# A change to a kernel

A Trainium2 kernel in Tile. Each change is traced through the code before it is run; then its result is given, and at the end why.

## The inputs

From the reference program:

~~~python
D_MODEL = 1024
BATCH = 1
SEQ = 512
DEPTH = 2
DEC_BATCH = 8
DEC_SEQ = 1
PAST_LEN = 4096
PAGE_SIZE = 128
N_MIXERS = 2
N_GDN = (DEPTH + 1) // 2
N_SSD = DEPTH // 2
CONV_W = 4
CHUNK = 64
GDN_HEADS = 8
GDN_DK = 128
GDN_DV = 128
GDN_QK = GDN_HEADS * GDN_DK
GDN_VD = GDN_HEADS * GDN_DV
GDN_CONV_DIM = 2 * GDN_QK + GDN_VD
GDN_IN = GDN_CONV_DIM + GDN_VD + 2 * GDN_HEADS
SSD_INNER = 2 * D_MODEL
SSD_HEADDIM = 64
SSD_HEADS = SSD_INNER // SSD_HEADDIM
SSD_GROUPS = 4
SSD_STATE = 128
SSD_HPG = SSD_HEADS // SSD_GROUPS
SSD_CONV_DIM = SSD_INNER + 2 * SSD_GROUPS * SSD_STATE
SSD_IN = SSD_INNER + SSD_CONV_DIM + SSD_HEADS
D_FF = 2816
FFN_CONV_W = 3
DN_ALPHA = (2 * DEPTH) ** 0.25
DN_BETA = (8 * DEPTH) ** -0.25
LN_EPS = 1e-5
RMS_EPS = 1e-6
kernel_name = "hybrid_gdn_mamba2_convffn_deepnorm_step"
~~~

## The kernel

This version passes the check below. Parts that the changes do not touch are left out, as marked.

~~~python
from contextlib import ExitStack
import numpy as np
import concourse.bass as bass
import concourse.tile as tile
from concourse import mybir
from concourse._compat import with_exitstack
F32 = mybir.dt.float32
F32R = mybir.dt.float32r
I32 = mybir.dt.int32
AF = mybir.ActivationFunctionType
ALU = mybir.AluOpType
AX = mybir.AxisListType
PSUM = bass.MemoryType.PSUM
DRAM = bass.MemoryType.DRAM
P = 128
D = 1024
KD = D // P
S = 512
B = 8
T = S + B
HT = T // 2
C = 4
H = 8
DEPTH = 2
ND = 8
NN = 1
NA = 4
NB = 12
GF = 4
SF = 6
HU = 9
HS = 3
NU = 5
DS = 3
NS = 5
KB = 3
FF = 2816
KF = FF // P
SH = 32
G = 4
KI = 16
ALPHA = (2 * DEPTH) ** 0.25
LN_EPS = 1e-5
RMS_EPS = 1e-6
PC = {}
# ... lines 46 to 53 left out
NPC = _n
NROW = 8 + 8 + 32 + 32
SORD = []
# ... lines 57 to 61 left out
SCONV = [x for x in SORD if x[0] != "z"]
def _bc(ap, dims):
    return ap.to_broadcast(dims)
class Net:
    def __init__(self, ctx, tc, a):
        self.tc, self.nc, self.a, self.ctx = tc, tc.nc, a, ctx
        nc = self.nc
        pool = lambda name, bufs=1, **k: ctx.enter_context(tc.tile_pool(name=name, bufs=bufs, **k))
# ... lines 70 to 82 left out
    def consts(self):
        nc, a, p = self.nc, self.a, self.const
        cn = p.tile([P, 7, P], F32, name="cn")
        nc.sync.dma_start(out=cn, in_=a["consts"])
        self.ident, self.U, self.ones, self.m16, self.bs16, self.bd16, self.last = (cn[:, i, :] for i in range(7))
        self.par = p.tile([P, NPC], F32, name="par")
        nc.sync.dma_start(out=self.par, in_=a["par"])
        self.mean = p.tile([P, P], F32, name="mean")
        nc.vector.memset(self.mean, 1.0 / D)
    def pcol(self, name, i):
        o = PC[name][0] + i
        return self.par[:, o:o + 1]
    SA = {"kt", "vt", "qt", "kqk", "cb", "bt", "xtk", "sst", "tok", "gcum", "scum", "slast", "str"}
    SC = {"w", "st", "drms", "yd", "mean"}
    SD = {"dks", "vnt", "o", "ot", "yo", "var"}
    SY = {"w", "st"}
    SX = {"xt", "z", "xz", "z64", "x64", "u", "wt"}
    def unit_bank(self):
        self.nb += 1
        if not self.scan and self.nb % 3 == 1:
            return self.pss.tile([P, 512], F32, tag="X", name="psl", bufs=1)[:, :HT]
        return self.psl.tile([P, HT], F32, tag="l", name="psl")
    def sp(self, name):
        if not self.scan and name in self.SA:
            self.na += 1
            return self.pss.tile([P, 512], F32, tag="AY"[self.na % 2], name=name, bufs=1)
        tag = "Y" if self.scanodd and name in self.SY else "A" if name in self.SA else "C" if name in self.SC else "D" if name in self.SD else "X" if name in self.SX and self.odd else "Y" if self.scanodd and name in self.SY else "B"
        return self.pss.tile([P, 512], F32, tag=tag, name=name, bufs=1)
# ... lines 111 to 134 left out
    def _unit(self, name, m, halves, nk, k0=0, chunk=None, tag=""):
        parts = []
        for k in range(k0, nk, 8):
            n = min(8, nk - k)
            if chunk is None:
                self.chunks.append(("w_" + name, m, k, n, len(self.units)))
                parts.append((len(self.chunks) - 1, 0, k, n))
            else:
                parts.append((len(self.chunks) - 1, chunk, k, n))
        self.units.append((name + tag, m, halves, parts))
    def _tail(self, name, nk, nsplit):
        for m in range(8 - nsplit):
            self._unit(name, m, (0, 1), nk)
        for h in (0, 1):
            for m in range(8 - nsplit, 8):
                self._unit(name, m, (h,), nk)
# ... lines 151 to 164 left out
    def _up(self, l):
        n = f"up{l}"
        for m in range(HU):
            self._unit(n, m, (0,), 8)
        for m in range(5):
            self._unit(n, m, (1,), 8)
        for m in range(KF):
            if m > 0 and m + 4 < KF:
                self._unit(n, m + 4, (1,) if m + 4 < HU else (0, 1), 8)
            self._unit(n, KF + m, (0, 1), 8)
    def lo_pool(self, i):
        name, _, halves, _ = self.units[i]
        return name in ("gin", "sin") and len(halves) == 2 and (name == "gin" or i % 4 != 3)
    def prep(self):
# ... lines 179 to 181 left out
        with self.tc.high_priority():
            raw = self.wp.tile([P, 8, P], F32, tag="raw", name="raw", bufs=2)
            nc.sync.dma_start(out=raw.rearrange("p k m -> p (k m)")[:, :kn * mw], in_=self.a[name][m][:, k0 * mw:(k0 + kn) * mw])
            raw = raw.rearrange("p k m -> p (k m)")[:, :kn * mw].rearrange("p (k m) -> p k m", m=mw)
            hi = self.wp.tile([P, 8, P], F32R, tag="hi", name="hi")
            lo = self.wp.tile([P, 8, P], F32R, tag="lo", name="lo")
            eng = nc.gpsimd if self.lo_pool(i) else nc.vector
            step = 8 if name in ("w_gin", "w_sin") else 4
            for k in range(0, kn, step):
                ks = slice(k, min(k + step, kn))
                nc.scalar.copy(out=hi[:, ks, :mw], in_=raw[:, ks, :])
                eng.tensor_tensor(out=lo[:, ks, :mw], in0=raw[:, ks, :], in1=hi[:, ks, :mw].bitcast(F32), op=ALU.subtract)
        self.ready[self.prepped] = (hi, lo)
        self.prepped += 1
    def unit(self, evac):
# ... lines 197 to 200 left out
        ps = {h: self.unit_bank() for h in halves}
        first, last = parts[0][2], parts[-1][2] + parts[-1][3] - 1
        for c, b0, k0, kn in parts:
            while self.prepped < min(c + 3, len(self.chunks)):
                self.prep()
            hi, lo = self.ready[c]
# ... lines 207 to 218 left out
    def next_name(self):
        return self.units[self.upos][0]
    def new_x(self):
        XH, XL = self.XH, self.XL
        self.src = lambda k: (XH[:, k, :], XL[:, k, :])
    def load_x(self):
        nc = self.nc
        self.prep()
        self.XH = self.big.tile([P, KD, T], F32R, name="XH")
        self.XL = self.big.tile([P, KD, T], F32R, name="XL")
        self.new_x()
        with self.tc.tile_pool(name="x0", bufs=8) as p:
            for k in range(KD):
                with self.tc.high_priority():
                    xt = p.tile([P, T], F32, tag="xf", name="xf")
                    nc.sync.dma_start(out=xt, in_=self.a["xT"][:, k, :])
                    nc.scalar.copy(out=self.XH[:, k, :], in_=xt)
                    nc.vector.tensor_tensor(out=self.XL[:, k, :], in0=xt, in1=self.XH[:, k, :].bitcast(F32), op=ALU.subtract)
        self.xd = self.a["xT"]
    def split(self, xf, hi, lo, eng=None):
        nc = self.nc
        nc.scalar.copy(out=hi, in_=xf)
        (eng or nc.gpsimd).tensor_tensor(out=lo, in0=xf, in1=hi.bitcast(F32), op=ALU.subtract)
    def ln_begin(self, pool, R, idx):
        self.R = R
        self.lnp = pool
        self.lni = idx
        self.lnacc = self.lnp.tile([P, T], F32, tag="lnacc", name="lnacc", bufs=1)
        self.lnshift, self.lnsq = (pool.tile([P, T], F32, tag=n, name=n, bufs=1) for n in ("lnshift", "lnsq"))
        self.lnrows = ([], [])
        self.xd_new = None if idx != 1 else self.dram.tile([P, KD, T], F32, tag=f"xd{idx}", name="xd")
    def new_xr(self):
        if self.lni % 2:
            return self.lnp.tile([P, HT], F32, tag="xr", name="xr", bufs=4)
        return self.up.tile([P, 3 + T], F32, tag="u", name="xr")[:, :HT]
    def ln_add(self, xr, out, m, h, ps):
        self.nc.sync.dma_start(out=xr, in_=self.xd[:, m, h * HT:h * HT + HT])
        self.nc.vector.scalar_tensor_tensor(out=out, in0=xr, scalar=ALPHA, in1=ps, op0=ALU.mult, op1=ALU.add)
    def ln_evac(self, name, m, h, ps):
# ... lines 258 to 261 left out
        shifted = len(rows) >= NS
        tt = lambda eng, o, x, y, op: eng.tensor_tensor(out=o, in0=x, in1=y, op=op)
        if name[-1] == "b" and (m, h) not in self.spilled:
            with self.tc.high_priority():
                tt(nc.vector, r, r, ps, ALU.add)
            if shifted:
                tt(nc.vector, r, r, shift, ALU.subtract)
        else:
            xr = self.new_xr()
            if name[-1] == "b":
# ... lines 272 to 274 left out
                if shifted:
                    tt(nc.vector, r, r, shift, ALU.subtract)
            else:
                if self.lni % 2:
# ... lines 279 to 281 left out
                if shifted:
                    nc.vector.scalar_tensor_tensor(out=xr, in0=xr, scalar=ALPHA, in1=shift, op0=ALU.mult, op1=ALU.subtract)
                    tt(nc.vector, r, xr, ps, ALU.add)
                else:
# ... lines 286 to 294 left out
        if n == NS:
            nc.gpsimd.tensor_tensor(out=acc, in0=acc, in1=r, op=ALU.add)
            pm = self.ln_mean("mean", acc)
            nc.scalar.activation(out=shift, in_=pm, func=AF.Identity, scale=float(KD / NS))
            for i, k in enumerate(rows):
                d = self.R[:, k, hs]
                (nc.vector if i % 2 else nc.gpsimd).tensor_tensor(out=d, in0=d, in1=shift, op=ALU.subtract)
                self.ln_square(k, hs, i == 0)
        elif n == KD:
# ... lines 304 to 306 left out
    def ln_mean(self, name, *xs):
        ps = self.sp(name)[:, :HT]
        for i, x in enumerate(xs):
            self.nc.tensor.matmul(out=ps, lhsT=self.mean, rhs=x, start=i == 0, stop=i == len(xs) - 1)
        return ps
    def ln_square(self, row, hs, first):
        nc = self.nc
        acc = self.lnsq[:, hs]
        sq = acc if first else self.lnp.tile([P, HT], F32, tag="sq", name="sq", bufs=2)
        nc.scalar.activation(out=sq, in_=self.R[:, row, hs], func=AF.Square)
        if not first:
            nc.gpsimd.tensor_tensor(out=acc, in0=acc, in1=sq, op=ALU.add)
    def ln_half(self, h, row):
# ... lines 320 to 322 left out
        rstd = self.lnp.tile([P, HT], F32, tag="rstd", name="rstd", bufs=1)
        sq = self.lnp.tile([P, HT], F32, tag="sq", name="sq", bufs=2)
# ... lines 325 to 327 left out
        with self.tc.high_priority():
            nc.scalar.activation(out=rstd, in_=pm, func=AF.Square)
            pc = self.lnp.tile([P, HT], F32, tag="sq", name="pc", bufs=2)
            nc.scalar.copy(out=pc, in_=pm)
            nc.vector.scalar_tensor_tensor(out=rstd, in0=pv, scalar=LN_EPS, in1=rstd, op0=ALU.add, op1=ALU.subtract)
            nc.vector.reciprocal(out=rstd, in_=rstd)
            nc.scalar.activation(out=rstd, in_=rstd, func=AF.Sqrt)
        for m in range(KD):
            if m in (3, 4, 5, 6, 7):
                nc.gpsimd.tensor_tensor(out=R[:, m, hs], in0=R[:, m, hs], in1=pc, op=ALU.subtract)
            else:
                nc.vector.tensor_tensor(out=R[:, m, hs], in0=R[:, m, hs], in1=pm, op=ALU.subtract)
        for m in range(KD):
            x = R[:, m, hs]
            g, b = self.pcol("lng", i * KD + m), self.pcol("lnb", i * KD + m)
            if last:
# ... lines 344 to 346 left out
                else:
                    nc.scalar.activation(out=x, in_=x, func=AF.Identity, bias=b, scale=g)
                if m in (1, 3, 5, 7):
                    f0 = max([k + 1 for k in (1, 3, 5, 7) if k < m], default=0)
                    nc.sync.dma_start(out=self.a["o_y"][:, f0:m + 1, hs], in_=R[:, f0:m + 1, hs])
            else:
                nc.vector.scalar_tensor_tensor(out=x, in0=x, scalar=g, in1=rstd, op0=ALU.mult, op1=ALU.mult)
                hi, lo = self.XH[:, m, hs], self.XL[:, m, hs]
                nc.scalar.activation(out=hi, in_=x, func=AF.Identity, bias=b)
                nc.vector.scalar_tensor_tensor(out=lo, in0=x, scalar=b, in1=hi.bitcast(F32), op0=ALU.add, op1=ALU.subtract)
                if i == 1:
                    nc.scalar.activation(out=x, in_=x, func=AF.Identity, bias=b)
                    nc.sync.dma_start(out=self.xd_new[:, m, hs], in_=x)
        if h == 1 and not last:
            self.xd = self.xd_new
            self.new_x()
    def conv(self, u, y, w, wname, bname, i, pre):
        nc = self.nc
        nc.scalar.activation(out=y, in_=u[:, w - 1:w - 1 + T], func=AF.Identity,
                             bias=self.pcol(bname, i), scale=self.pcol(wname, i * w + w - 1))
        for j in range(w - 2, -1, -1):
            nc.vector.scalar_tensor_tensor(out=y[:, :S], in0=u[:, j:j + S], scalar=self.pcol(wname, i * w + j),
                                           in1=y[:, :S], op0=ALU.mult, op1=ALU.add)
        nc.vector.tensor_tensor(out=y[:, S:], in0=y[:, S:], in1=pre, op=ALU.add)
    def first_half(self, w, key, ps, keep):
        nc = self.nc
        if keep:
            u = self.new_u(w)
            nc.scalar.copy(out=u[:, w - 1:w - 1 + HT], in_=ps)
        else:
            t = self.up.tile([P, HT], F32, tag="uh", name="uh", bufs=2)
            nc.scalar.copy(out=t, in_=ps)
            u = self.dram.tile([P, HT], F32, tag="u%s%d" % key, name="ud")
            nc.sync.dma_start(out=u, in_=t)
        self.us[key] = u, keep
    def second_half(self, w, key, ps):
        nc = self.nc
        u, keep = self.us.pop(key)
        if not keep:
            d, u = u, self.new_u(w)
            nc.sync.dma_start(out=u[:, w - 1:w - 1 + HT], in_=d)
        nc.scalar.copy(out=u[:, w - 1 + HT:w - 1 + T], in_=ps)
        return u
    def new_u(self, w):
        u = self.up.tile([P, 3 + T], F32, tag="u", name="u")
        self.nc.gpsimd.memset(u[:, :w - 1], 0.0)
        return u
    def ffn(self, l):
        nc, tc, a = self.nc, self.tc, self.a
        W = 3
        with tc.tile_pool(name=f"ffn{l}", bufs=1) as fp:
            fh = fp.tile([P, KF, T], F32R, name="fh")
            fl = fp.tile([P, KF, T], F32R, name="fl")
            with tc.tile_pool(name=f"up{l}", bufs=1) as p:
                pre, cout = self.conv_setup(p, a["fcache"][:, l], KF, W, "fcw", l * KF)
                ss = {}
                def evac(name, m, h, ps):
                    hs = slice(h * HT, h * HT + HT)
                    if m < KF:
                        if h == 0:
                            self.first_half(W, (name, m), ps, m < NU or m >= HU)
                        else:
                            u = self.second_half(W, (name, m), ps)
                            s = p.tile([P, T], F32, tag="s", name="s", bufs=5)
# ... lines 411 to 419 left out
                    else:
                        m -= KF
                        f = p.tile([P, HT], F32, tag="f", name="f", bufs=3)
# ... lines 423 to 429 left out
            with tc.tile_pool(name=f"lnf{l}", bufs=1) as lp:
                self.ln_begin(lp, lp.tile([P, KD, T], F32, name="R"), 2 * l + 1)
                while self.upos < len(self.units) and self.next_name() == f"down{l}":
                    self.unit(self.ln_evac)
    def conv_setup(self, p, cache_in, n, w, wname, w0):
        nc = self.nc
        pre = p.tile([P, n, B], F32, name="pre")
        cout = p.tile([P, n, w - 1 + B], F32, name="cout")
        with self.tc.tile_pool(name="cset", bufs=1) as q:
            cache = q.tile([P, n, w - 1, B], F32, name="cache")
# ... lines 440 to 442 left out
            tmp = q.tile([P, n, B], F32, name="pretmp")
# ... lines 444 to 448 left out
    def transpose(self, out, in_, n=P):
        self.nc.tensor.transpose(out=out, in_=in_, identity=self.ident[:n, :n])
    def softplus(self, pool, z, n, tag):
        nc = self.nc
        t = {k: pool.tile([P, n], F32, tag=tag + k, name=tag + k) for k in "ewqr"}
        e, w, q, r = (t[k] for k in "ewqr")
        nc.vector.scalar_tensor_tensor(out=w, in0=z, scalar=-1.0, in1=z, op0=ALU.mult, op1=ALU.min)
        nc.scalar.activation(out=e, in_=w, func=AF.Exp)
        nc.vector.tensor_scalar(out=w, in0=e, scalar1=2.0, scalar2=None, op0=ALU.add)
        nc.vector.reciprocal(out=w, in_=w)
# ... lines 459 to 464 left out
        nc.vector.tensor_tensor(out=r, in0=r, in1=w, op=ALU.mult)
        nc.vector.scalar_tensor_tensor(out=r, in0=z, scalar=0.0, in1=r, op0=ALU.max, op1=ALU.add)
        return r
    def rsqrt_small(self, pool, x, y, n, tag):
        nc = self.nc
        t = pool.tile([P, n], F32, tag=tag, name=tag, bufs=2)
        nc.vector.tensor_scalar(out=y.bitcast(I32), in0=x.bitcast(I32), scalar1=-0.5, scalar2=float(0x5F3759DF),
                                op0=ALU.mult, op1=ALU.add)
        for _ in range(3):
            nc.vector.tensor_tensor(out=t, in0=x, in1=y, op=ALU.mult)
            nc.vector.scalar_tensor_tensor(out=t, in0=t, scalar=-0.5, in1=y, op0=ALU.mult, op1=ALU.mult)
            nc.vector.scalar_tensor_tensor(out=y, in0=t, scalar=1.5, in1=y, op0=ALU.add, op1=ALU.mult)
    def rsqrt(self, out, ps, eps):
        nc = self.nc
        nc.vector.tensor_scalar(out=out, in0=ps, scalar1=eps, scalar2=None, op0=ALU.add)
        nc.vector.reciprocal(out=out, in_=out)
        nc.scalar.activation(out=out, in_=out, func=AF.Sqrt)
    def tokens(self, pool, raw, name):
        nc = self.nc
        tk = pool.tile([P, C + 1, 64], F32, name=name)
        nc.vector.memset(tk[:, C, :], 0.0)
        ps = self.sp("tok")
        for c in range(C):
            self.transpose(ps[:, c * 64:c * 64 + 64], raw[:, c * P:(c + 1) * P], 64)
        self.transpose(ps[:B, C * 64:C * 64 + 64], raw[:, S:T], 64)
        nc.scalar.copy(out=tk[:, :C, :], in_=ps[:, :C * 64].rearrange("p (c f) -> p c f", f=64))
        nc.scalar.copy(out=tk[:B, C, :], in_=ps[:B, C * 64:C * 64 + 64])
        return tk
    def gdn(self):
        nc, tc, a = self.nc, self.tc, self.a
        W = 4
        with tc.tile_pool(name="gdnr", bufs=1) as rp:
            R = self.R = rp.tile([P, KD, T], F32, name="R")
            pre, cout = self.conv_setup(rp, a["gcache"], 24, W, "gcw", 0)
            self.Xi = rp.tile([P, C, 16], F32, name="Xi")
            nc.sync.dma_start(out=self.Xi, in_=a["xinit"])
            with tc.tile_pool(name="gates", bufs=1) as p:
                self.gdn_gates(rp, p)
            with tc.tile_pool(name="gdn", bufs=1) as p:
                self.Z = [p.tile([P, C, n], F32, name=f"Z{n}") for n in (P, 32)]
                nc.gpsimd.memset(self.Z[0], 0.0)
                us, st = {}, {}
                def evac(name, m, h, ps):
                    if m >= 24:
                        z = self.up.tile([P, HT], F32, tag="uh", name="z", bufs=2)
# ... lines 510 to 520 left out
                    if h == 1:
                        hd, j = divmod(m, 3)
                        if j == 0:
                            st["kq", hd] = p.tile([P, 2, T], F32, tag="kq", name="kq", bufs=3)
# ... lines 525 to 527 left out
                        else:
                            y = st["v", hd] = p.tile([P, T], F32, tag="v", name="v", bufs=2)
# ... lines 530 to 555 left out
                for h in range(H - NN, H):
                    self.gdn_norm(p, h, xs.pop(0))
                for h in range(max(H - ND, 0), H):
                    self.unit(evac)
                nc.sync.dma_start(out=a["o_gconv"], in_=cout)
                self.scan = False
                def first(name, m, h, ps):
                    r = R[:, m, h * HT:h * HT + HT]
                    xr = self.up.tile([P, HT], F32, tag="uh", name="xr", bufs=2)
                    nc.scalar.copy(out=r, in_=ps)
                    nc.sync.dma_start(out=xr, in_=self.xd[:, m, h * HT:h * HT + HT])
                    nc.vector.scalar_tensor_tensor(out=r, in0=xr, scalar=ALPHA, in1=r, op0=ALU.mult, op1=ALU.add)
# ... lines 568 to 574 left out
            with tc.tile_pool(name="lng", bufs=1) as lp:
# ... lines 576 to 578 left out
    def gate_rows(self, q):
        nc = self.nc
        rows = q.tile([P, NROW], F32, name="rows")
        nc.sync.dma_start(out=rows, in_=self.a["rows"].partition_broadcast(P))
        raw = self.up.tile([P, 3 + T], F32, tag="u", name="raw")[:64]
        return raw, rows
    def gdn_gates(self, p, q):
        nc = self.nc
        self.dec = p.tile([P, C, H], F32, name="gdec")
        self.egl = p.tile([P, C, H], F32, name="egl")
        self.beta = p.tile([P, C + 1, H], F32, name="beta")
        self.eg = p.tile([P, C, H], F32, name="eg")
        gc = p.tile([P, C * H], F32, name="gc")
        self.gcum = gc.rearrange("p (c h) -> p c h", h=H)
        self.ngc = p.tile([P, C, H], F32, name="ngc")
        self.dbeta = p.tile([P, H, B], F32, name="dbeta")
        self.deg = self.keep.tile([P, H, B], F32, tag="k1", name="deg")
        self.qd2 = p.tile([P, H, B], F32, name="qd2")
        self.ud = p.tile([P, H, B], F32, name="ud")
        self.kqv = p.tile([P, H, 3, B], F32, name="kqv")
        self.vn = self.keep.tile([P, H, B], F32, tag="k0", name="vn")
        raw, rows = self.gate_rows(q)
        def evac(name, m, h, ps):
            nc.scalar.copy(out=raw[:, h * HT:h * HT + HT], in_=ps[:64])
        self.unit(evac)
        self.gdn_gates2(q, raw, rows, gc)
    def gdn_gates2(self, p, raw, rows, gc):
        nc = self.nc
        tk = self.tokens(p, raw, "gtk")
        NB = (C + 1) * H
        beta = self.beta
        nc.scalar.activation(out=beta, in_=tk[:, :, 0:H], func=AF.Exp, scale=-1.0)
        nc.vector.tensor_scalar(out=beta, in0=beta, scalar1=1.0, scalar2=None, op0=ALU.add)
        nc.vector.reciprocal(out=beta, in_=beta)
        z = p.tile([P, C + 1, H], F32, name="gz")
        nc.vector.tensor_tensor(out=z, in0=tk[:, :, 32:32 + H], in1=_bc(rows[:, None, 0:H], [P, C + 1, H]), op=ALU.add)
        sp = self.softplus(p, z.rearrange("p c h -> p (c h)"), NB, "gsp").rearrange("p (c h) -> p c h", h=H)
        ea = p.tile([P, H], F32, name="gea")
        nc.scalar.activation(out=ea, in_=rows[:, H:2 * H], func=AF.Exp)
        g = p.tile([P, C + 1, H], F32, name="gg")
        nc.vector.scalar_tensor_tensor(out=g, in0=sp, scalar=-1.0, in1=_bc(ea[:, None, :], [P, C + 1, H]),
                                       op0=ALU.mult, op1=ALU.mult)
        ps = self.sp("gcum")
        nc.tensor.matmul(out=ps[:, :C * H], lhsT=self.U, rhs=g[:, :C, :].rearrange("p c h -> p (c h)"), start=True, stop=True)
        nc.vector.tensor_copy(out=gc, in_=ps[:, :C * H])
        nc.vector.tensor_scalar(out=self.ngc.rearrange("p c h -> p (c h)"), in0=gc, scalar1=-1.0, scalar2=None, op0=ALU.mult)
        self.transpose(ps[:C * H, P:2 * P], self.ngc.rearrange("p c h -> p (c h)"))
        gr = p.tile([C * H, P], F32, name="gr")
        nc.vector.tensor_copy(out=gr, in_=ps[:C * H, P:2 * P])
        self.gd = self.dram.tile([H, C, P], F32, name="gd")
        for c in range(C):
            nc.sync.dma_start(out=self.gd[:, c, :], in_=gr[c * H:(c + 1) * H, :])
        glast = p.tile([P, C, H], F32, name="glast")
        nc.tensor.matmul(out=ps[:, 2 * P:2 * P + C * H], lhsT=self.last, rhs=gc, start=True, stop=True)
        nc.vector.tensor_copy(out=glast.rearrange("p c h -> p (c h)"), in_=ps[:, 2 * P:2 * P + C * H])
        nc.vector.tensor_tensor(out=self.dec, in0=glast, in1=self.gcum, op=ALU.subtract)
        nc.scalar.activation(out=self.dec, in_=self.dec, func=AF.Exp)
        nc.scalar.activation(out=self.egl, in_=glast, func=AF.Exp)
        nc.scalar.activation(out=self.eg, in_=self.gcum, func=AF.Exp)
        dd = p.tile([B, 2, H], F32, name="gdd")
        nc.vector.tensor_copy(out=dd[:, 0, :], in_=beta[:B, C, :])
        nc.scalar.activation(out=dd[:, 1, :], in_=g[:B, C, :], func=AF.Exp)
        ddd = self.dram.tile([B, 2, H], F32, name="ddd")
        nc.sync.dma_start(out=ddd, in_=dd)
        db = p.tile([P, B, 2, H], F32, name="gdb")
# ... lines 644 to 646 left out
    def gdn_decays(self, p, h):
        nc = self.nc
        both = p.tile([P, 2, C, P], F32, tag="gbc", name="gbc", bufs=4)
        qe, gbc = both[:, 0], both[:, 1]
        nc.sync.dma_start(out=qe, in_=self.gd[h].rearrange("c t -> (c t)").partition_broadcast(P))
        for c in range(C):
            nc.vector.tensor_scalar(out=gbc[:, c, :], in0=qe[:, c, :], scalar1=self.gcum[:, c, h:h + 1], scalar2=0.0,
                                    op0=ALU.add, op1=ALU.max)
        nc.scalar.activation(out=both, in_=both, func=AF.Exp, scale=-1.0)
        return gbc, qe
    def gdn_head(self, p, h, kq, v, decays):
        nc = self.nc
        E, qe = decays
        M = p.tile([P, C, P], F32, tag="M", name="M", bufs=3)
        ps4 = lambda n: self.sp(n).rearrange("p (c k) -> p c k", k=P)
# ... lines 662 to 665 left out
        ss = p.tile([P, C], F32, tag="ss", name="ss", bufs=2)
        Kd = p.tile([P, C, P], F32, tag="Kd", name="Kd", bufs=4)
        for c in range(C):
            nc.scalar.activation(out=Kd[:, c, :], in_=kt[:, c, :], func=AF.Square, accum_out=ss[:, c:c + 1])
        for c in range(C):
            nc.scalar.mul(out=Kd[:, c, :], in_=kt[:, c, :], mul=self.dec[:, c, h:h + 1])
        nc.vector.tensor_scalar(out=ss, in0=ss, scalar1=1e-6, scalar2=None, op0=ALU.add)
        nb = p.tile([P, C], F32, tag="nb", name="nb", bufs=2)
# ... lines 674 to 676 left out
        Kc = p.tile([P, C - 1, P], F32, tag="Kc", name="Kc", bufs=3)
        nc.vector.tensor_tensor(out=Kc, in0=kt[:, 1:, :], in1=_bc(self.eg[:, 1:, h:h + 1], [P, C - 1, P]), op=ALU.mult)
        for half in range(2):
            ps = self.sp("kqk").rearrange("p (c n) -> p c n", c=2)
            for j in range(2):
                c = 2 * half + j
                nc.tensor.matmul(out=ps[:, j, :], lhsT=kq[:, 0, cs(c)], rhs=kq[:, :, cs(c)], start=True, stop=True)
            hc = slice(2 * half, 2 * half + 2)
            nc.vector.tensor_tensor(out=M[:, hc, :], in0=E[:, hc, :], in1=ps[:, :, :P], op=ALU.mult)
            nc.vector.tensor_tensor(out=E[:, hc, :], in0=E[:, hc, :], in1=ps[:, :, P:], op=ALU.mult)
        nc.gpsimd.tensor_tensor(out=E, in0=E, in1=_bc(self.U[:, None, :], [P, C, P]), op=ALU.mult)
        Xe = p.tile([P, C, P], F32, tag="Xe", name="Xe", bufs=1)
        nc.gpsimd.tensor_tensor(out=Xe, in0=M, in1=_bc(self.bs16[:, None, :], [P, C, P]), op=ALU.mult)
        Ac = p.tile([P, C, 16], F32, tag="Ac", name="Ac", bufs=1)
# ... lines 691 to 693 left out
        Ad = self.dram.tile([8, 16, C, 16], F32, tag=f"Ad{h}", name="Ad")
        nc.sync.dma_start(out=Ad.rearrange("b i c j -> (b i) c j"), in_=Ac)
        Dt = p.tile([P, 1041], F32, tag="D", name="D", bufs=1)
        D = Dt[:, :1024].rearrange("p (i c j) -> p i c j", c=C, j=16)
# ... lines 698 to 700 left out
        rk = p.tile([P, C], F32, tag="rk", name="rk", bufs=2)
# ... lines 702 to 706 left out
        sq = p.tile([P, C], F32, tag="sq", name="sq", bufs=4)
# ... lines 708 to 712 left out
        Vc = p.tile([P, C, P], F32, tag="Vc", name="Vc", bufs=3)
        for c in range(C):
            nc.scalar.mul(out=Vc[:, c, :], in_=vt[:, c, :], mul=rk[:, c:c + 1])
        nc.gpsimd.tensor_tensor(out=qe, in0=kq[:, 1, :S].rearrange("p (c t) -> p c t", t=P), in1=qe, op=ALU.mult)
        X16 = p.tile([P, C, 16], F32, tag="X16", name="X16", bufs=2)
        nc.gpsimd.tensor_copy(out=X16, in_=self.Xi)
        tmp = p.tile([P, 2, C, 16], F32, tag="Xtmp", name="Xtmp", bufs=2)
        pairs = D.rearrange("p (a t) c j -> p a t c j", t=2)
        link = Dt[:, 1:1041].rearrange("p (a r) -> p a r", r=130)[:, :, :64].rearrange("p a (c j) -> p a c j", j=16)[:, :, :, 0]
        fill = p.tile([P, 8, C, 16], F32, tag="Xe", name="fill", bufs=1)
# ... lines 723 to 732 left out
        X = p.tile([P, C, P], F32, tag="X", name="X", bufs=2)
# ... lines 734 to 738 left out
        XT = p.tile([P, C, P], F32, tag="XT", name="XT", bufs=2)
        nc.scalar.copy(out=XT, in_=xp)
        Z = self.Z[0]
# ... lines 742 to 744 left out
        ps = self.sp("z")[:, :C * 64].rearrange("p (c k) -> p c k", k=64)
# ... lines 746 to 749 left out
        ps = self.sp("xz").rearrange("p (t c k) -> p t c k", t=2, k=64)
# ... lines 751 to 757 left out
        Z = self.Z[1]
        halves = [(slice(b, b + 32), slice(b + 32, b + 64)) for b in (0, 64)]
        ps = self.sp("z")[:, :C * 32].rearrange("p (c k) -> p c k", k=32)
# ... lines 761 to 765 left out
        ps = self.sp("xz")[:, :2 * C * 32].rearrange("p (t c k) -> p t c k", t=2, k=32)
# ... lines 767 to 776 left out
        ps = self.sp("z64")[:, :C * 64].rearrange("p (c k) -> p c k", k=64)
        for c in range(C):
            nc.tensor.matmul(out=ps[64:, c, :], lhsT=M[:64, c, 64:], rhs=X[:64, c, :64], start=True, stop=True)
        Z = p.tile([P, C, 64], F32, tag="Z64", name="Z64", bufs=1)
        nc.scalar.copy(out=Z[64:], in_=ps[64:])
        ps = self.sp("x64")[:, :C * 64].rearrange("p (c k) -> p c k", k=64)
# ... lines 783 to 785 left out
        uo = p.tile([P, C, P], F32, tag="uo", name="uo", bufs=3)
        ps = ps4("u")
# ... lines 788 to 790 left out
        WT = p.tile([P, C - 1, P], F32, tag="WT", name="WT", bufs=3)
        ps = ps4("wt")
# ... lines 793 to 796 left out
        su = p.tile([P, C], F32, tag="su", name="su", bufs=4)
        return dict(h=h, Kd=Kd, WT=WT, QK=E, qe=qe, uo=uo, su=su, sq=sq, S=None)
    def gdn_chunk(self, p, c, x):
        nc = self.nc
# ... lines 801 to 805 left out
        ps = self.sp("st")[:, :P]
        nc.tensor.matmul(out=ps, lhsT=x["Kd"][:, c, :], rhs=w, start=True, stop=True)
        Sn = p.tile([P, P], F32, tag="Sn", name="Sn", bufs=3)
# ... lines 809 to 812 left out
        ps = self.sp("o")[:, :P]
        if c:
            nc.tensor.matmul(out=ps, lhsT=x["qe"][:, c, :], rhs=St, start=True, stop=False)
        nc.tensor.matmul(out=ps, lhsT=x["QK"][:, c, :], rhs=w, start=c == 0, stop=True)
        nc.scalar.copy(out=x["uo"][:, c, :], in_=ps)
# ... lines 818 to 821 left out
    def gdn_norm(self, p, h, x):
        nc = self.nc
        t = p.tile([P, C], F32, tag="nt", name="nt", bufs=2)
        f = p.tile([P, C], F32, tag="nf", name="nf", bufs=2)
# ... lines 826 to 830 left out
        ps = self.sp("ot").rearrange("p (c k) -> p c k", k=P)
        for c in range(C):
            self.transpose(ps[:, c, :], uo[:, c, :])
        z = self.R[:, h, :S]
        nc.scalar.mul(out=z, in_=ps.rearrange("p c k -> p (c k)"), mul=self.pcol("gnw", 0))
    def gdn_decode(self, p, h):
        nc = self.nc
        HB = B // 2
        kqv = self.kqv[:, h]
        k, q, vd = (kqv[:, t, :] for t in range(3))
        pr = p.tile([P, 2, B], F32, tag="pr", name="pr", bufs=2)
# ... lines 842 to 844 left out
        ps = self.sp("dks")
        nc.tensor.matmul(out=ps[:, P:P + 2 * B].rearrange("p (t b) -> p t b", t=2), lhsT=self.ones, rhs=pr, start=True, stop=True)
        self.transpose(ps[:2 * B, :P], kqv[:, :2, :].rearrange("p t b -> p (t b)"))
        rows = p.tile([2 * B, P], F32, tag="vr", name="vr", bufs=2)
        nc.scalar.copy(out=rows, in_=ps[:2 * B, :P])
        dk = p.tile([P, 2, B], F32, tag="dk", name="dk", bufs=2)
        nc.vector.tensor_copy(out=dk, in_=ps[:, P:P + 2 * B].rearrange("p (t b) -> p t b", t=2))
        kr = self.dram.tile([2, B, P], F32, tag=f"kr{h}", name="kr")
        nc.sync.dma_start(out=kr.rearrange("t b d -> (t b) d"), in_=rows)
        ks = p.tile([P, 2, B], F32, tag="ks", name="ks", bufs=2)
        for i in range(2):
            bs = slice(i * HB, i * HB + HB)
            Sd = p.tile([P, HB, P], F32, tag="Sd", name="Sd", bufs=2)
            nc.sync.dma_start(out=Sd, in_=self.a["gstate"][:, h, bs])
            for t in range(2):
                m = p.tile([P, HB, P], F32, tag="kb", name="kb", bufs=KB)
# ... lines 861 to 864 left out
        sm = p.tile([P, 4, B], F32, tag="sm", name="sm", bufs=2)
# ... lines 866 to 871 left out
        nc.vector.tensor_tensor(out=t, in0=t, in1=ks[:, 0, :], op=ALU.mult)
        nc.vector.tensor_tensor(out=vn, in0=vd, in1=t, op=ALU.subtract)
        nc.vector.tensor_tensor(out=vn, in0=vn, in1=bh, op=ALU.mult)
        nc.vector.tensor_tensor(out=vn, in0=vn, in1=rk, op=ALU.mult)
# ... lines 876 to 881 left out
    def gdn_state(self, p, after, h, i, kr):
        bs = slice(i * B // 2, (i + 1) * B // 2)
        self.state(p, after, self.a["gstate"][:, h, bs], kr[0, bs], self.deg[:, h, bs], self.vn[:, h, bs], self.a["o_gdec"][:, h, bs])
    def state(self, p, after, src, row, decay, col, dst):
        nc = self.nc
        D4 = [P, B // 2, P]
        St = p.tile(D4, F32, tag="Sd", name="Sd", bufs=2)
        nc.gpsimd.tensor_copy(out=St[:, 0, :1], in_=after)
        nc.sync.dma_start(out=St, in_=src)
        t = p.tile(D4, F32, tag="Sr", name="Sr", bufs=2)
# ... lines 892 to 897 left out
    def gdn_decode_norm(self, p, h0, h1):
# ... lines 899 to 901 left out
        t = p.tile([P, n, B], F32, name=f"dnt{h0}")
# ... lines 903 to 905 left out
        ps = self.sp("drms")[:, :n * B].rearrange("p (h b) -> p h b", b=B)
# ... lines 907 to 910 left out
    def ssd(self):
        nc, tc, a = self.nc, self.tc, self.a
        W = 4
        with tc.tile_pool(name="ssdr", bufs=1) as rp:
            new_y = lambda dt: rp.tile([P, T], dt, tag="y", name="y", bufs=KI + 1)
            Y = [new_y(F32) for _ in range(KI)]
            self.Y = lambda k: Y[k]
            pre, cout = self.conv_setup(rp, a["scache"], 24, W, "scw", 0)
            with tc.tile_pool(name="ssd", bufs=1) as p:
                nc.sync.dma_start(out=a["o_sold"], in_=a["sold"])
                raw = self.up.tile([P, 3 + T], F32, tag="u", name="raw")[:64]
                st = {}
                def evac(name, m, h, ps):
# ... lines 924 to 929 left out
                    if kind == "z":
                        if h == 0:
                            st["z", j] = p.tile([P, T], F32, tag="z", name="z", bufs=2)
# ... lines 933 to 941 left out
                    else:
# ... lines 943 to 945 left out
                        else:
                            y = st[kind] = p.tile([P, T], F32, tag=kind, name=kind, bufs=2)
# ... lines 948 to 956 left out
                early = [self.up.tile([P, 3 + T], F32R, tag="u", name="yh")[:, :T] for _ in range(2)]
# ... lines 958 to 960 left out
                self.xsum = self.dram.tile([P, KD, T], F32, name="xsum")
                def first(name, m, h, ps):
                    t = self.up.tile([P, 3 + T], F32, tag="u", name="xs")[:, :T]
                    xs = t[:, HT:]
                    self.ln_add(t[:, :HT], xs, m, h, ps)
                    nc.sync.dma_start(out=self.xsum[:, m, h * HT:h * HT + HT], in_=xs)
                    self.spilled.add((m, h))
# ... lines 968 to 973 left out
            with tc.tile_pool(name="lns", bufs=1) as lp:
                self.ln_begin(lp, lp.tile([P, KD, T], F32, name="lR"), 2)
# ... lines 976 to 978 left out
    def ssd_gates(self, pp, raw):
        nc = self.nc
        self.acum = pp.tile([P, C, SH], F32, name="acum")
        self.sdec = pp.tile([P, C, SH], F32, name="sdec")
        self.eal = pp.tile([P, C, SH], F32, name="eal")
        self.dt = pp.tile([P, C + 1, SH], F32, name="dt")
        self.ddt = self.keep.tile([P, B, 2, 16], F32, name="ddt")
        self.xdd = self.keep.tile([P, 16, B], F32, name="xdd")
        self.ad = self.dram.tile([SH, C, P], F32, name="ad")
        self.ade = self.dram.tile([SH, C, P], F32, name="ade")
        with self.tc.tile_pool(name="sgate", bufs=1) as p:
            rows = p.tile([P, NROW], F32, name="rows")
            nc.sync.dma_start(out=rows, in_=self.a["rows"].partition_broadcast(P))
            tk = self.tokens(p, raw, "stk")
            N = (C + 1) * SH
            z = p.tile([P, C + 1, SH], F32, name="sz")
            nc.vector.tensor_tensor(out=z, in0=tk[:, :, :SH], in1=_bc(rows[:, None, 16:48], [P, C + 1, SH]), op=ALU.add)
            dt = self.softplus(p, z.rearrange("p c h -> p (c h)"), N, "ssp")
            nc.vector.tensor_copy(out=self.dt.rearrange("p c h -> p (c h)"), in_=dt)
            ea = p.tile([P, SH], F32, name="sea")
            nc.scalar.activation(out=ea, in_=rows[:, 48:80], func=AF.Exp)
            da = p.tile([P, C + 1, SH], F32, name="sda")
            nc.vector.scalar_tensor_tensor(out=da, in0=self.dt, scalar=-1.0, in1=_bc(ea[:, None, :], [P, C + 1, SH]),
                                           op0=ALU.mult, op1=ALU.mult)
            ps = self.sp("scum")
            nc.tensor.matmul(out=ps[:, :P], lhsT=self.U, rhs=da[:, :C, :].rearrange("p c h -> p (c h)"), start=True, stop=True)
            ac = self.acum.rearrange("p c h -> p (c h)")
            nc.vector.tensor_copy(out=ac, in_=ps[:, :P])
            ps2 = self.sp("slast")
            nc.tensor.matmul(out=ps2[:, :P], lhsT=self.last, rhs=ac, start=True, stop=True)
            nc.scalar.activation(out=self.eal.rearrange("p c h -> p (c h)"), in_=ps2[:, :P], func=AF.Exp)
            sd = self.sdec.rearrange("p c h -> p (c h)")
            nc.vector.tensor_tensor(out=sd, in0=ps2[:, :P], in1=ac, op=ALU.subtract)
            nc.scalar.activation(out=sd, in_=sd, func=AF.Exp)
            eac = p.tile([P, P], F32, name="eac")
            nc.scalar.activation(out=eac, in_=ac, func=AF.Exp)
            for src, dst, nm in ((ac, self.ad, "a"), (eac, self.ade, "e")):
                ps3 = self.sp("str")
                self.transpose(ps3[:, :P], src)
                row = p.tile([P, P], F32, name="row" + nm)
                nc.vector.tensor_copy(out=row, in_=ps3[:, :P])
                for c in range(C):
                    nc.sync.dma_start(out=dst[:, c, :], in_=row[c * SH:(c + 1) * SH, :])
            dd = p.tile([B, 2, 2, 16], F32, name="sdd")
            nc.vector.tensor_copy(out=dd[:, :, 0, :], in_=self.dt[:B, C, :].rearrange("b (i s) -> b s i", s=2))
            nc.scalar.activation(out=dd[:, :, 1, :], in_=da[:B, C, :].rearrange("b (i s) -> b s i", s=2), func=AF.Exp)
            ddd = self.dram.tile([2, B, 2, 16], F32, name="sddd")
            for s in range(2):
                nc.sync.dma_start(out=ddd[s], in_=dd[:, s])
                nc.sync.dma_start(out=self.ddt[64 * s:64 * s + 64], in_=ddd[s].rearrange("b t i -> (b t i)").partition_broadcast(64))
    def ssd_group(self, p, g, Bt, Ct):
        nc, a = self.nc, self.a
        CB = p.tile([P, C, P], F32, tag="CB", name="CB", bufs=2)
        ps = self.sp("cb").rearrange("p (c k) -> p c k", k=P)
        for c in range(C):
            cs = slice(c * P, (c + 1) * P)
            nc.tensor.matmul(out=ps[:, c, :], lhsT=Bt[:, cs], rhs=Ct[:, cs], start=True, stop=True)
        nc.vector.tensor_tensor(out=CB, in0=ps, in1=_bc(self.U[:, None, :], [P, C, P]), op=ALU.mult)
        ps = self.sp("bt").rearrange("p (c k) -> p c k", k=P)
        for c in range(C):
            self.transpose(ps[:, c, :], Bt[:, c * P:(c + 1) * P])
        Bk = p.tile([P, C, P], F32, tag="Bk", name="Bk", bufs=1)
        nc.scalar.copy(out=Bk, in_=ps)
        hs = slice(8 * g, 8 * g + 8)
        xdt = p.tile([P, C, 8, 64], F32, tag="xdt", name="xdt", bufs=1)
# ... lines 1044 to 1052 left out
        for c in range(C):
            xd = p.tile([P, 8, 64], F32, tag="xd", name="xd", bufs=2)
# ... lines 1055 to 1057 left out
            Sn = p.tile([P, 8, 64], F32, tag="Sn", name="Sn", bufs=4)
# ... lines 1059 to 1066 left out
        for q in range(4):
# ... lines 1068 to 1070 left out
            for s in range(2):
                h = h0 + s
                E = p.tile([P, C, P], F32, tag="sE", name="sE", bufs=4)
                nc.sync.dma_start(out=E, in_=self.ad[h].rearrange("c t -> (c t)").partition_broadcast(P))
                for c in range(C):
                    nc.vector.tensor_scalar(out=E[:, c, :], in0=E[:, c, :], scalar1=self.acum[:, c, h:h + 1], scalar2=0.0,
                                            op0=ALU.subtract, op1=ALU.min)
                nc.scalar.activation(out=E, in_=E, func=AF.Exp)
                eng = nc.vector if s else nc.gpsimd
                eng.tensor_tensor(out=E, in0=E, in1=CB, op=ALU.mult)
# ... lines 1081 to 1087 left out
            ea = p.tile([P, S], F32, tag="ea", name="ea", bufs=2)
# ... lines 1089 to 1095 left out
    def ssd_bcast(self, p, g, Bt, Ct):
        nc = self.nc
        ps = self.sp("bct")
        self.transpose(ps[:B, :P], Bt[:, S:])
        self.transpose(ps[:B, P:2 * P], Ct[:, S:])
        bc = p.tile([B, 2, P], F32, tag="bc", name="bc", bufs=2)
        nc.scalar.copy(out=bc, in_=ps[:B, :2 * P].rearrange("p (t n) -> p t n", t=2))
        t = p.tile([B, P + 1], F32, tag="bct", name="bct", bufs=2)
        nc.vector.tensor_tensor(out=t[:, :P], in0=bc[:, 0, :], in1=bc[:, 1, :], op=ALU.mult)
        nc.vector.tensor_reduce(out=t[:, P:], in_=t[:, :P], axis=AX.X, op=ALU.add)
        bd = self.dram.tile([2, B, P], F32, tag=f"bd{g}", name="bd")
        for i in range(2):
            nc.sync.dma_start(out=bd[i], in_=bc[:, i, :])
        cd = self.dram.tile([B, 1], F32, tag=f"cd{g}", name="cd")
        nc.sync.dma_start(out=cd, in_=t[:, P:])
        c = p.tile([P, B, P], F32, tag="cbc", name="cbc", bufs=2)
        nc.sync.dma_start(out=c, in_=bd[1].rearrange("b n -> (b n)").partition_broadcast(P))
        d = p.tile([P, B], F32, tag="bcd", name="bcd", bufs=2)
        nc.sync.dma_start(out=d, in_=cd.rearrange("b o -> (b o)").partition_broadcast(P))
        return c, d, bd
    def ssd_decode(self, p, g, q, x, bcs):
        nc, a = self.nc, self.a
        i = 4 * g + q
        HB = B // 2
# ... lines 1120 to 1122 left out
        y = p.tile([P, B], F32, tag="dy", name="dy", bufs=2)
        t = p.tile([P, B], F32, tag="dyt", name="dyt", bufs=2)
        for j in range(2):
            bs = slice(j * HB, j * HB + HB)
            Sd = p.tile([P, HB, P], F32, tag="Sd", name="Sd", bufs=3)
# ... lines 1128 to 1135 left out
    def ssd_state(self, p, after, i, j, bd):
        bs = slice(j * B // 2, (j + 1) * B // 2)
        self.state(p, after, self.a["sstate"][:, i, bs], bd[0][bs], self.ddt[:, bs, 1, i], self.xdd[:, i, bs], self.a["o_sdec"][:, i, bs])
    def ssd_norm(self, p, g):
        nc = self.nc
        sc = float((4 * P) ** -0.5)
        acc = p.tile([P, T], F32, tag="nacc", name="nacc", bufs=1)
        for j in range(4):
            y = self.Y(4 * g + j)
            if j == 0:
                nc.scalar.activation(out=acc, in_=y, func=AF.Square, scale=sc)
            else:
                sq = p.tile([P, T], F32, tag="nsq", name="nsq", bufs=2)
                nc.scalar.activation(out=sq, in_=y, func=AF.Square, scale=sc)
                nc.gpsimd.tensor_tensor(out=acc, in0=acc, in1=sq, op=ALU.add)
        f = p.tile([P, T], F32, tag="nf", name="nf", bufs=1)
# ... lines 1152 to 1159 left out
    def run(self):
        self.load_x()
        self.consts()
        self.gdn()
        self.ffn(0)
        self.ssd()
        self.ffn(1)
@with_exitstack
def trunk_kernel(ctx: ExitStack, tc: tile.TileContext, a: dict):
    Net(ctx, tc, a).run()
def _tiles(w, cols=P):
    k, m = w.shape
    return np.ascontiguousarray(w.reshape(k // P, P, m // cols, cols).transpose(2, 1, 0, 3)).reshape(m // cols, P, -1)
def _blocks(t, k0, k1):
    n = k1 - k0
    per = 8 // n
    r = (t.shape[0] + per - 1) // per
    o = np.zeros((r * per, P, n * P), t.dtype)
    o[:t.shape[0]] = t[:, :, k0 * P:k1 * P]
    return np.ascontiguousarray(o.reshape(r, per, P, n * P).transpose(0, 2, 1, 3)).reshape(r, P, -1)
def _feat(v, width=1):
    v = np.asarray(v)
    lead = v.shape[:-1]
    v = v.reshape(-1, v.shape[-1] // P, P).transpose(2, 1, 0)
    return np.ascontiguousarray(v).reshape((P, v.shape[1]) + lead)
def _gcols():
    order = []
    for h in range(H):
        order += [h, H + h, 2 * H + h]
    return order
def _scols():
    return [{"x": 4 * g + j, "B": KI + g, "C": KI + G + g}[k] for k, g, j in SCONV]
# ... lines 1192 to 1218 left out
    def put(name, v):
        s, w = PC[name]
        par[:, s:s + w] = v.reshape(P, w)
# ... lines 1222 to 1253 left out
OUTS = {
# ... lines 1255 to 1259 left out
def unpack(r):
    y = r["o_y"].transpose(2, 1, 0).reshape(T, D)
    def conv(a, inv, w):
        if inv is not None:
            b = np.empty_like(a)
            b[:, inv] = a
            a = b
        return a.transpose(2, 1, 0).reshape(w - 1 + B, -1)
# ... lines 1268 to 1273 left out
    gs = np.ascontiguousarray(r["o_gdec"].transpose(2, 1, 3, 0))[None]
    sp = np.ascontiguousarray(r["o_sstate"].reshape(P, SH, 64).transpose(1, 2, 0))[None, None]
    ss = np.ascontiguousarray(r["o_sdec"].transpose(2, 1, 0, 3).reshape(B, SH, 64, P))[None]
    fp, fs = [], []
    for l in range(DEPTH):
# ... lines 1279 to 1282 left out
def kernel(**inputs):
# ... lines 1284 to 1287 left out
    for n, v in arrays.items():
        aps[n] = nc.dram_tensor(n, v.shape, mybir.dt.from_np(v.dtype), kind="ExternalInput").ap()
    for n, shape in OUTS.items():
        aps[n] = nc.dram_tensor(n, shape, F32, kind="ExternalOutput").ap()
# ... lines 1292 to 1296 left out
~~~

## The check

Each version is built for the chip and then run in the instruction-level simulator with its race detector on. The run must end, and the outputs must be finite and agree with the reference within bounds. A version can fail by a data race, a semaphore race, a deadlock, NaN or inf, wrong values, a read of memory that it has not written, or a refusal by the build. The simulator fills memory that was never written with NaN and refuses most reads of bytes that still belong to an earlier tile. Tile gives a tile its slot at its first write; tiles of one tag take their slots in the order in which the code first writes them, while other ready work may be reordered; a deadlock over slots is found when the kernel is built.

## Change 1, to the kernel above

~~~diff
--- before.py
+++ after.py
@@ -650,9 +650,8 @@
         qe, gbc = both[:, 0], both[:, 1]
         nc.sync.dma_start(out=qe, in_=self.gd[h].rearrange("c t -> (c t)").partition_broadcast(P))
         for c in range(C):
-            nc.vector.tensor_scalar(out=gbc[:, c, :], in0=qe[:, c, :], scalar1=self.gcum[:, c, h:h + 1], scalar2=0.0,
-                                    op0=ALU.add, op1=ALU.max)
-        nc.scalar.activation(out=both, in_=both, func=AF.Exp, scale=-1.0)
+            nc.scalar.activation(out=gbc[:, c, :], in_=qe[:, c, :], func=AF.Exp, scale=-1.0, bias=self.ngc[:, c, h:h + 1])
+        nc.scalar.activation(out=qe, in_=qe, func=AF.Exp, scale=-1.0)
         return gbc, qe
     def gdn_head(self, p, h, kq, v, decays):
         nc = self.nc
@@ -682,8 +681,8 @@
                 c = 2 * half + j
                 nc.tensor.matmul(out=ps[:, j, :], lhsT=kq[:, 0, cs(c)], rhs=kq[:, :, cs(c)], start=True, stop=True)
             hc = slice(2 * half, 2 * half + 2)
-            nc.vector.tensor_tensor(out=M[:, hc, :], in0=E[:, hc, :], in1=ps[:, :, :P], op=ALU.mult)
-            nc.vector.tensor_tensor(out=E[:, hc, :], in0=E[:, hc, :], in1=ps[:, :, P:], op=ALU.mult)
+            nc.vector.scalar_tensor_tensor(out=M[:, hc, :], in0=E[:, hc, :], scalar=1.0, in1=ps[:, :, :P], op0=ALU.min, op1=ALU.mult)
+            nc.vector.scalar_tensor_tensor(out=E[:, hc, :], in0=E[:, hc, :], scalar=1.0, in1=ps[:, :, P:], op0=ALU.min, op1=ALU.mult)
         nc.gpsimd.tensor_tensor(out=E, in0=E, in1=_bc(self.U[:, None, :], [P, C, P]), op=ALU.mult)
         Xe = p.tile([P, C, P], F32, tag="Xe", name="Xe", bufs=1)
         nc.gpsimd.tensor_tensor(out=Xe, in0=M, in1=_bc(self.bs16[:, None, :], [P, C, P]), op=ALU.mult)
@@ -978,7 +977,7 @@
             self.spilled = set()
     def ssd_gates(self, pp, raw):
         nc = self.nc
-        self.acum = pp.tile([P, C, SH], F32, name="acum")
+        self.nacum = pp.tile([P, C, SH], F32, name="nacum")
         self.sdec = pp.tile([P, C, SH], F32, name="sdec")
         self.eal = pp.tile([P, C, SH], F32, name="eal")
         self.dt = pp.tile([P, C + 1, SH], F32, name="dt")
@@ -1002,8 +1001,9 @@
                                            op0=ALU.mult, op1=ALU.mult)
             ps = self.sp("scum")
             nc.tensor.matmul(out=ps[:, :P], lhsT=self.U, rhs=da[:, :C, :].rearrange("p c h -> p (c h)"), start=True, stop=True)
-            ac = self.acum.rearrange("p c h -> p (c h)")
+            ac = p.tile([P, P], F32, name="acum")
             nc.vector.tensor_copy(out=ac, in_=ps[:, :P])
+            nc.scalar.mul(out=self.nacum.rearrange("p c h -> p (c h)"), in_=ps[:, :P], mul=-1.0)
             ps2 = self.sp("slast")
             nc.tensor.matmul(out=ps2[:, :P], lhsT=self.last, rhs=ac, start=True, stop=True)
             nc.scalar.activation(out=self.eal.rearrange("p c h -> p (c h)"), in_=ps2[:, :P], func=AF.Exp)
@@ -1073,11 +1073,8 @@
                 E = p.tile([P, C, P], F32, tag="sE", name="sE", bufs=4)
                 nc.sync.dma_start(out=E, in_=self.ad[h].rearrange("c t -> (c t)").partition_broadcast(P))
                 for c in range(C):
-                    nc.vector.tensor_scalar(out=E[:, c, :], in0=E[:, c, :], scalar1=self.acum[:, c, h:h + 1], scalar2=0.0,
-                                            op0=ALU.subtract, op1=ALU.min)
-                nc.scalar.activation(out=E, in_=E, func=AF.Exp)
-                eng = nc.vector if s else nc.gpsimd
-                eng.tensor_tensor(out=E, in0=E, in1=CB, op=ALU.mult)
+                    nc.scalar.activation(out=E[:, c, :], in_=E[:, c, :], func=AF.Exp, bias=self.nacum[:, c, h:h + 1])
+                nc.vector.scalar_tensor_tensor(out=E, in0=E, scalar=1.0, in1=CB, op0=ALU.min, op1=ALU.mult)
                 for c in range(C):
                     nc.tensor.matmul(out=yd[64 * s:64 * s + 64, c * P:(c + 1) * P], lhsT=xdt[:, c, 2 * q + s, :], rhs=E[:, c, :],
                                      start=True, stop=True)
~~~

### Trace

1. The diff, in order.
 - `gdn_decays`: four VectorE `tensor_scalar` ops and one Exp over `both` become four ScalarE Exp ops, `qe` to `gbc`, with bias `self.ngc[:, c, h:h + 1]`, plus an in-place Exp of `qe`. Tag `gbc` (bufs 4) is unchanged.
 - `gdn_head`: two VectorE `tensor_tensor` ops become `scalar_tensor_tensor` with `op0=ALU.min`, scalar 1.0, and a PSUM `in1` from `kqk`.
 - `ssd_gates`: `self.acum` in `pp` becomes `self.nacum`, same shape. `ac` becomes a new [128, 128] tile in `sgate`, and a ScalarE multiply by -1 reads the `scum` bank.
 - `ssd_group`: four VectorE subtract/min ops, one Exp and an alternating GpSimd/VectorE multiply become four biased Exp ops in place on `E` and one VectorE min/multiply. Tag `sE` (bufs 4) is unchanged.

2. Is the GDN sign right? The rows in `self.gd` come from a transpose of `self.ngc`, so `qe[s, c, t]` holds -gcum[t]. The old code formed max(-gcum[t] + gcum[s], 0) and took exp of its negative, which is exp(min(gcum[t] - gcum[s], 0)). The new Exp has scale -1 and bias -gcum[s], so it gives exp(gcum[t] - gcum[s]). The Trainium skill's ScalarE page gives `func(scale * in + bias)`, with the bias unscaled, so the sign holds. The later `min` with 1 equals the old clamp because exp is monotone.

3. Who writes `self.ngc`, and does it live long enough? `gdn_gates(rp, p)` allocates it from its first argument, `rp`, which stays open through the heads. The line `out=self.ngc.rearrange(...)`, `scalar1=-1.0`, fills all 32 columns. For c=0, h=0 column 0 is read; for c=2, h=5 column 21; for c=3, h=7 column 31. All lie within the 32 columns written.

4. Does the in-place Exp destroy `qe` too early? For c=0 to 3 each Exp reads `qe[:, c, :]` and writes `gbc[:, c, :]`; only afterwards does `nc.scalar.activation(out=qe, in_=qe, ...)` overwrite. `gbc` is `both[:, 1]` and `qe` is `both[:, 0]`, so the two are disjoint. The write-after-read dependency is on tracked tiles, and ScalarE's queue is stated as strict FIFO. The final `qe` is exp(gcum[t]), as before, and the function returns the pair in the same order.

5. Does every consumer of the GDN `E` see the clamp? The pair is unpacked as `E, qe = decays`. For half 0, `hc` is 0:2, and for half 1 it is 2:4. First `M[:, hc, :]` takes min(E, 1) times the first 128 columns of `ps`; then `E[:, hc, :]` takes min(E, 1) times the second 128. The first op does not write `E`, so the second clamps the raw exponential itself. After the two halves all four chunks are clamped, before the GpSimd mask by U. The lines between the unpacking and this loop are left out in part; the printed ones use `kt`, `ss`, `Kd`, `nb` and `Kc`, not `E`.

6. Are the new `scalar_tensor_tensor` operands legal? Each of the two in `gdn_head` has one SBUF input and one PSUM input, which meets the rule of at most one PSUM tensor input on VectorE. Outputs are SBUF fp32 [128, 2, 128], matching `ps[:, :, :P]` and `ps[:, :, P:]`. The scalar is an immediate. In place, out and in0 coincide exactly, with no shifted overlap. Start partitions are 0 throughout.

7. Can the unclamped exponential overflow and do harm? For t < s, gcum[t] - gcum[s] is positive: the sum of up to 127 step decays. Above about 88, fp32 exp gives +inf. min(inf, 1) is 1, so the multiply sees 1 and the U mask sees a finite number; no inf times zero is formed. The exponent is a difference of finite numbers, so it cannot be NaN. Hence nothing non-finite goes past the clamp. What remains is whether a transient inf in `gbc` or `sE` is itself met and rejected. The sizes of the A and dt inputs are not printed, so overflow is possible but not established.

8. Is the SSD sign right? `self.ad` receives the transposed `ac`, so `E` first holds ac[t]. The old subtract and min gave min(ac[t] - ac[s], 0). `self.nacum` is -1.0 times the same PSUM values, so the new Exp gives exp(ac[t] - ac[s]). `CB` is already masked by U, and clamping before the product gives the old value. For h=0, c=0 column 0 of `nacum` is read; for h=17, c=2 column 81; for h=31, c=3 column 127. All are written by the one [128, 128] multiply.

9. Does moving `ac` into `sgate` leave a dangling reader? The printed readers are the `self.last` matmul, the `sd` subtraction, the `eac` Exp and the transpose for `self.ad`. All are inside the `with` block. The only printed later user of `self.acum` was the replaced line in `ssd_group`, which now names `self.nacum`. Parts of `ssd_group` are left out and cannot be checked for another reader. `nacum` sits in `pp`, where `acum` sat.

10. Does a second reader of the `scum` bank collide? VectorE copies `ps[:, :P]` while ScalarE's multiply reads the same columns. The skill says ScalarE and VectorE reads on one bank and quadrant raise `PSUM_COLLISION`. Both accesses go through one tracked tile, and Tile serializes two engines on a bank within a tensor. The bank's release also depends on both readers, so a later tile of that tag cannot take it early.

11. Space and slots: `sgate` gains 128 × 4 = 512 bytes per partition and `pp` gains nothing; the total cannot be formed because the enclosing pools are partly left out. No tagged tile changes its order of first write: `both`, `M`, `E` and `sE` are first written as before, by the same DMA or product. No new slot cycle appears.

12. Neighbours and removed work in `ssd_group`: DMA fills `E`, four Exp ops rewrite disjoint 128-column blocks in place, VectorE multiplies all of them, and matmuls read. Each edge is on one tile. With GpSimd dropped for s=0, its dependency now falls on VectorE.

13. Weighing: arithmetic, lifetimes, operands and ordering all close. The riskiest new access is the unclamped Exp into `gbc` and `sE`; it is closed for values by `scalar=1.0` with `op0=ALU.min` ahead of every product. The residual doubt is an intermediate infinity being rejected, which the printed lines do not establish. The forecast is a pass.

Verdict before the run: it passes the check (chance of passing: 70 in 100).

### Result

The version produced NaN or inf.

~~~text
NonfiniteError: dt.float32@gbc_2593_set:[[1024, 128], [1, 128]]_acted has 2597 nonfinite elements, 15.850830078125%
~~~

## Trying a fix

Step 7 found this: `gbc_2593` is the tile that the biased Exp in `gdn_decays` writes, and 2597 of its [128, 128] outputs, 15.85%, are infinite and refused before `op0=ALU.min`. The clamp must precede Exp; `ssd_group` has the same slip, and its Relu needs the positive `acum`.

~~~diff
--- before.py
+++ after.py
@@ -651,6 +651,6 @@
         nc.sync.dma_start(out=qe, in_=self.gd[h].rearrange("c t -> (c t)").partition_broadcast(P))
         for c in range(C):
-            nc.scalar.activation(out=gbc[:, c, :], in_=qe[:, c, :], func=AF.Exp, scale=-1.0, bias=self.ngc[:, c, h:h + 1])
-        nc.scalar.activation(out=qe, in_=qe, func=AF.Exp, scale=-1.0)
+            nc.scalar.activation(out=gbc[:, c, :], in_=qe[:, c, :], func=AF.Relu, bias=self.gcum[:, c, h:h + 1])
+        nc.scalar.activation(out=both, in_=both, func=AF.Exp, scale=-1.0)
         return gbc, qe
     def gdn_head(self, p, h, kq, v, decays):
@@ -978,5 +978,5 @@
     def ssd_gates(self, pp, raw):
         nc = self.nc
-        self.nacum = pp.tile([P, C, SH], F32, name="nacum")
+        self.acum = pp.tile([P, C, SH], F32, name="acum")
         self.sdec = pp.tile([P, C, SH], F32, name="sdec")
         self.eal = pp.tile([P, C, SH], F32, name="eal")
@@ -1002,7 +1002,6 @@
             ps = self.sp("scum")
             nc.tensor.matmul(out=ps[:, :P], lhsT=self.U, rhs=da[:, :C, :].rearrange("p c h -> p (c h)"), start=True, stop=True)
-            ac = p.tile([P, P], F32, name="acum")
+            ac = self.acum.rearrange("p c h -> p (c h)")
             nc.vector.tensor_copy(out=ac, in_=ps[:, :P])
-            nc.scalar.mul(out=self.nacum.rearrange("p c h -> p (c h)"), in_=ps[:, :P], mul=-1.0)
             ps2 = self.sp("slast")
             nc.tensor.matmul(out=ps2[:, :P], lhsT=self.last, rhs=ac, start=True, stop=True)
@@ -1074,5 +1073,6 @@
                 nc.sync.dma_start(out=E, in_=self.ad[h].rearrange("c t -> (c t)").partition_broadcast(P))
                 for c in range(C):
-                    nc.scalar.activation(out=E[:, c, :], in_=E[:, c, :], func=AF.Exp, bias=self.nacum[:, c, h:h + 1])
+                    nc.scalar.activation(out=E[:, c, :], in_=E[:, c, :], func=AF.Relu, scale=-1.0, bias=self.acum[:, c, h:h + 1])
+                nc.scalar.activation(out=E, in_=E, func=AF.Exp, scale=-1.0)
                 nc.vector.scalar_tensor_tensor(out=E, in0=E, scalar=1.0, in1=CB, op0=ALU.min, op1=ALU.mult)
                 for c in range(C):
~~~

Relu on ScalarE forms max(gcum[s] - gcum[t], 0), and likewise with `acum`, so each Exp with scale -1 sees a non-positive argument and stays at or below 1. The per-chunk work stays off VectorE and GpSimd; the later `min` is harmless. `sgate` loses 512 bytes per partition and `pp` gains none. The remaining risk is Relu support in the simulator or a left-out reader of `nacum`; neither seems likely. Chance of passing: 90 in 100.

The patched version passed the check.

The pass confirms the Relu form in both functions together; the `ssd_group` hunk was not tested alone, and the patched version was not run on a chip. The message names only the tile of `gdn_decays`, so an overflow in `ssd_group` with these inputs is inferred from the code and was not shown. The patch cures the overflow and puts the clamp on ScalarE. It gives up `nacum` with its multiply, the separate `ac` tile in `sgate`, and the single op that formed the difference and its Exp together. The three `min` with 1.0 are now idle. The forecast's "left-out reader of `nacum`" was no risk: change 1 introduced that name, with one reader, which the patch replaced.

## Why change 1 failed

The deciding rule is the check's: a version fails by "NaN or inf", and an activation's own result on the way, as this Exp's, counts too. Before the change, `op1=ALU.max` with 0.0 in `gdn_decays`, and `op1=ALU.min` with 0.0 in `ssd_group`, held each exponent at or below zero.

On a chip (not run) the harm would likely be none: any oversized value, or +inf, meets min with 1.0 before a product.

The trace in hindsight. Step 7 left its own finding open. "min(inf, 1) is 1" and "nothing non-finite goes past the clamp" answer whether the outputs stay finite, not whether the Exp's own result does.

The check lists "NaN or inf" among the failures, apart from its demand that the outputs be finite. Step 13 left the rejection of a transient inf open as something "the printed lines do not establish", although the check's list does not limit NaN or inf to the outputs.

Step 7 rightly left overflow "possible but not established", yet step 13 forecast a pass on it. The printed lines pointed the other way: the old code clamped the difference before Exp in four VectorE ops per head, and up to 127 decays add up in a chunk, so an average near 0.7 per step is enough.

The algebra of steps 2 and 8 and the final clamped values in step 5 hold. The patched version passed, and no second fault showed.

To carry over. When a change moves a clamp from before an Exp to after it, bound the exponent over the masked half too, and test the Exp's own output against a check that rejects inf on the way, not only the clamped product.
